# A change to a kernel

A Trainium2 kernel in raw Bass. Each change is traced through the code before it is run; then its result is given, and at the end why.

## The inputs

From the reference program:

~~~python
D_MODEL = 1024
BATCH = 1
SEQ = 256
DEPTH = 2
N_EVEN = (DEPTH + 1) // 2
N_ODD = DEPTH // 2
HEAD_DIM = 64
CONV_W = 3
A_W = D_MODEL // 2
B_W = D_MODEL - A_W
POOL_WINDOWS = (2, 4, 8, 16)
N_POOL = len(POOL_WINDOWS)
POOL_G = B_W // N_POOL
EV_IN_W = 3 * A_W + B_W
MIX_W = A_W + B_W
H_FOX = D_MODEL // (2 * HEAD_DIM)
H_MOBA = D_MODEL // (2 * HEAD_DIM)
H_ATT = H_FOX + H_MOBA
ATT_W = H_ATT * HEAD_DIM
OD_IN_W = 3 * ATT_W + H_FOX
ATTN_SCALE = HEAD_DIM ** -0.5
FOX_Q_BLOCK = 128
MOBA_BLOCK = 256
MOBA_TOPK = 3
MOBA_Q_CHUNK = 32
T5_BUCKETS = 32
T5_MAX_DIST = 128
FORGET_BIAS_INIT = 2.0
D_FF = 2816
RMS_EPS = 1e-6
GRID_W = 64
CTX_LEN = 256
N_MIXERS = 2
N_A = (DEPTH + 1) // 2
N_B = DEPTH // 2
MLA_HEADS = 8
QK_NOPE = 128
QK_ROPE = 64
V_DIM = 128
QK_DIM = QK_NOPE + QK_ROPE
Q_LORA = 384
KV_LORA = 256
ROPE_THETA = 10000.0
Q_BLOCK = 128
GM_CHUNK = 128
GM_GROUPS = 8
GM_HALF = 2 * D_MODEL
GM_GROUP_DIM = GM_HALF // GM_GROUPS
FFN_HIDDEN = 4 * D_MODEL
N_MOD = 6
def setup_inputs(seed=0):
    out = dict(first_inputs(seed))
    for name, value in second_inputs(seed + 1).items():
        if name != "x":
            out[name + "_2"] = value
    return out
def setup_inputs(seed=0):
    import zlib
    import numpy as np
    out = dict(_drawn_inputs(seed))
    spreads = {}
    factors = {'ffn_conv_b': 7.127,
     'ctx_2': 3.587,
     'norm_mix_g_2': 3.264,
     'mla_q_a_norm_2': 8.0,
     'mla_kv_a_norm_2': 8.0,
     'mla_q_norm_2': 8.0,
     'mla_k_norm_2': 8.0,
     'gm_ln_g_2': 5.544,
     'gm_ln_b_2': 24.295,
     'gm_bs_2': 5.722,
     'norm_ffn_g_2': 4.521}
    for name, (base, spread) in spreads.items():
        noise = np.random.default_rng([zlib.crc32(name.encode()), seed]).standard_normal(out[name].shape)
        drawn = base * np.exp(spread * noise) if base else spread * noise
        out[name] = jnp.asarray(drawn.astype(out[name].dtype))
    for name, factor in factors.items():
        out[name] = (out[name] * factor).astype(out[name].dtype)
    return out
~~~

## The kernel

This version passes the check below. Parts that the changes do not touch are left out, as marked.

~~~python
from contextlib import ExitStack
import concourse.bass as bass
from concourse import mybir
F32 = mybir.dt.float32
F32R = mybir.dt.float32r
ALU = mybir.AluOpType
ACT = mybir.ActivationFunctionType
AX = mybir.AxisListType
P = 128
S = 256
TT = S // P
D = 1024
KB = D // P
FF = 2816
FFB = FF // P
HID = 4096
GMH = 2048
EPS = 1e-6
SLOTS = 4
SLOT_W = 2048
HD = 64
HEADS = 16
FOX = 8
MH = 8
NOPE, ROPE, VD = 128, 64, 128
QKD = NOPE + ROPE
QL, KVL = 384, 256
# ... lines 28 to 36 left out
ROW = {}
# ... lines 38 to 43 left out
class Aff:
    def __init__(self, c, reg=None, k=0):
        self.c, self.reg, self.k = c, reg, k
    def __add__(self, n):
        return Aff(self.c + n, self.reg, self.k)
    def __sub__(self, n):
        return self + (-n)
    def __mul__(self, n):
        return Aff(self.c * n, self.reg, self.k * n)
def val(x):
    if not isinstance(x, Aff):
        return x
    return x.c if x.reg is None else x.reg * x.k + x.c
def build(nc, I, out):
    ctx = ExitStack()
    with ctx:
        def sb(name, shape, dt=F32):
            return ctx.enter_context(nc.sbuf_tensor(name, shape, dt))
        def sem(name):
            return ctx.enter_context(nc.semaphore(name))
# ... lines 64 to 70 stand in the diff
        acc = sb("acc", [P, 5, 1024])
        work = sb("work", [P, 7424])
        cst = sb("cst", [P, C_ALL])
# ... lines 74 to 79 left out
        wf = sb("wf", [P, KB, 8])
        zf = sb("zf", [P, 5, 16])
        rs = sb("rs", [P, 40])
# ... lines 83 to 89 stand in the diff
        causal = cst[:, C_MASK:C_MASK + P]
# ... lines 91 to 94 left out
        def wk(a, n):
            return work[:, a:a + n]
        hs = wk(0, 2048).rearrange("p (t d) -> p t d", t=TT)
        xf = wk(4096, 2048).rearrange("p (k t) -> p k t", k=KB)
        xn_hi3 = xn_hi[:, :].rearrange("p (k t) -> p k t", k=KB)
        xn_lo3 = xn_lo[:, :].rearrange("p (k t) -> p k t", k=KB)
# ... lines 101 to 104 left out
            return vec[:, c:c + 1]
# ... lines 106 to 111 stand in the diff
            v = kview(w)
            return lambda j: v[:, :, bass.ds(val(j * stride + c0), n)]
# ... lines 114 to 120 left out
        def add(src, kb, n, at=0):
# ... lines 122 to 130 left out
        T_POOL = len(width)
# ... lines 132 to 154 left out
        R_STEPS = HID // 256
# ... lines 156 to 172 left out
        T_QK = len(width)
# ... lines 174 to 180 left out
        T_ODO = len(width)
# ... lines 182 to 191 left out
        T_HEAD = len(width)
# ... lines 193 to 207 left out
        GM_STEPS = GMH // 256
        T_GM = add_paired(f_src(gm_w), t_src(I["gm_w_out_2"][0], 2), GM_STEPS)
        T_RELU1 = add_paired(*relu_sources(1), R_STEPS, I["ffn_w1_2"][1])
        N_TILES = len(width)
# ... lines 212 to 222 stand in the diff
        spare = width[T_HEAD]
# ... lines 224 to 226 left out
        la_qst = w_hi[s_r][:, spare + 512:spare + 768]
# ... lines 228 to 233 stand in the diff
        U_FFN1 = U_FFN0 + 16
        U_BC1 = U_FFN1 + 32
        U_RELU0 = U_BC1 + 3
        U_BC2 = U_RELU0 + 32
        U_GM = U_BC2 + 5
        U_RELU1 = U_GM + 8
        U_BC3 = U_RELU1 + 8
        stage = wk(6144, ROW_TILES * P).rearrange("p (r c) -> p r c", r=ROW_TILES)
        row_pieces, at = [], 0
        for name, n in ROWS:
            src = I[name]
            if name.endswith(("q_norm_2", "k_norm_2")):
                src = src[0:1, 0:P]
            else:
                while len(src.shape) > 1:
                    src = src.rearrange("a b -> (a b)") if len(src.shape) == 2 else src.rearrange("a b c -> (a b c)")
                src = src.rearrange("(r c) -> r c", c=P)
# ... lines 251 to 256 left out
        hi_done, lo_done, w_used = sem("hi_done"), sem("lo_done"), sem("w_used")
        side_full = [sem(f"side_full{i}") for i in range(SLOTS)]
        side_used = sem("side_used")
        in_h = [sem(f"in_h{t}") for t in range(TT)]
        part_hi, part_lo = sem("part_hi"), sem("part_lo")
        in_rows_b = sem("in_rows_b")
        first_rows = [x for x in row_pieces if x[0] == 0]
        later_rows = [x for x in row_pieces if x[0]]
        in_cst, in_rows, in_small = sem("in_cst"), sem("in_rows"), sem("in_small")
        vec_ps, vec_ready, cs_ready = sem("vec_ps"), sem("vec_ready"), sem("cs_ready")
        rb_ready, half_ready, rows_ps, rows_sb, rows_out = sem("rb_ready"), sem("half_ready"), sem("rows_ps"), sem("rows_sb"), sem("rows_out")
        bias_in, ctx_in = sem("bias_in"), sem("ctx_in")
        h_ready, sq_done, rstd_ready = sem("h_ready"), sem("sq_done"), sem("rstd_ready")
        hs_ready, xt_ps, xf_ready = sem("hs_ready"), sem("xt_ps"), sem("xf_ready")
        xn_ready = sem("xn_ready")
        fold_done, sel_ready, ada_ps, mod_ready = sem("fold_done"), sem("sel_ready"), sem("ada_ps"), sem("mod_ready")
        all_out = sem("all_out")
# ... lines 274 to 285 stand in the diff
                   "head_kv", "kqlo", "values", "a_rstd", "kn", "qpe", "kq_ps", "kq", "s_ps", "max", "exp", "p", "t_ps", "pt_a", "pt_d",
                   "o_ps", "ohi", "a_ready")
        GM = group("gm", "v", "sq", "rstd", "norm", "ws_in", "ws_ps", "ws", "bs_in", "u", "vs", "m_ps",
# ... lines 289 to 311 left out
        HEAD = {n: k for k, n in enumerate(["ev", "ffn0", "od", "ffn1", "relu0", "relu1"])}
# ... lines 313 to 329 left out
        def f_at(j, steps):
            if j < 3:
                return j
            return 2 * j - 1 if j < steps - 1 else 2 * j - 2
# ... lines 334 to 421 left out
        def _(act):
            def split(t):
                t = t if isinstance(t, Aff) else Aff(t)
                if t.c >= N_TILES:
                    return
                s, w = t.c % SLOTS, width[t.c]
                act.wait_ge(raw_full[s], val(Aff(landed[t.c], t.reg, t.k * 16 // SLOTS)))
                if t.c >= SLOTS:
                    act.wait_ge(w_used, val(t - (SLOTS - 1)))
                nc.scalar.activation(w_hi[s][:, 0:w], raw[s][:, 0:w], ACT.Copy).then_inc(hi_done, 1)
# ... lines 432 to 485 left out
            def head_copy(name, tile):
                k = HEAD[name]
                act.wait_ge(head_t, k + 1)
                nc.scalar.activation(wk(0, 512), ps[0][:, :], ACT.Copy).then_inc(head_cp, 1)
                act.wait_ge(w_used, tile + 2)
# ... lines 491 to 496 stand in the diff
                nc.scalar.activation(w_hi[t % SLOTS][:, 0:w], raw[t % SLOTS][:, 0:w], ACT.Copy).then_inc(part_hi, 1)
                nc.scalar.activation(w_hi[t % SLOTS][:, w:2 * w], raw[t % SLOTS][:, w:2 * w], ACT.Copy).then_inc(hi_done, 1)
# ... lines 499 to 588 left out
            norm("od", lambda b: col("mix_norm_g", 8 + b), late=(T_QK + 2, T_QK + 3))
# ... lines 590 to 600 stand in the diff
                if j == 3:
# ... lines 602 to 606 left out
            def at_exp(i):
                act.wait_ge(AT["max"], 2 * i + 2)
                s, c = at_sb[i % 4], 32 + 4 * (i % 4)
                src = s if i < FOX else at_bank(i)
# ... lines 611 to 760 left out
            split(T_WO + 4)
# ... lines 762 to 777 stand in the diff
                        split(f + 4)
# ... lines 779 to 791 stand in the diff
            norm("gm", lambda b: mod[:, 24 + b:25 + b], lambda b: mod[:, 16 + b:17 + b], late=(T_GMV + 2, T_GMV + 3))
            gm_v = wk(0, 4096).rearrange("p (t d) -> p t d", t=TT)
            for c in range(4):
                act.wait_ge(w_used, T_GMV + 2 * c + 2)
                for t in range(TT):
# ... lines 797 to 808 stand in the diff
                c = 512 * gm_slot(j)
                nc.scalar.activation(a_hi[:, c:c + 512], gm_t[par], ACT.Copy).then_inc(GM["ahi"], 1)
                if j < 2 or j == GM_STEPS - 1:
# ... lines 812 to 814 left out
            act.wait_ge(GM["ws"], 2)
# ... lines 816 to 848 left out
        la_kpe = acc[:, 2, 0:KT * ROPE].rearrange("p (t d) -> p t d", t=KT)
        la_rot = acc[:, 2, 256:256 + TT * ROPE].rearrange("p (t d) -> p t d", t=TT)
# ... lines 851 to 857 stand in the diff
        @block.vector
        def _(dve):
# ... lines 860 to 864 left out
            def split(t):
                t = t if isinstance(t, Aff) else Aff(t)
                if t.c >= N_TILES:
                    return
                s, w = t.c % SLOTS, width[t.c]
# ... lines 870 to 875 stand in the diff
                    c = RCOL[name] + t
                    nc.vector.tensor_scalar(hs[:, t, :], src[:, t, :], rstd[:, c:c + 1], None, ALU.mult).then_inc(hs_ready, 1)
# ... lines 878 to 917 left out
            def ada(s, slot, kb, also=None):
                s = s if isinstance(s, Aff) else Aff(s)
                tile = side[:, s.c % SLOTS, :]
                dve.wait_ge(side_full[s.c % SLOTS], val(Aff(16 * (s.c // SLOTS + 1), s.reg, s.k * 4)))
                if kb.reg is None and kb.c == 0:
                    if also is not None:
                        nc.vector.tensor_scalar(acc[:, also, :], tile, cs[:, 8:9], None, ALU.mult)
                    nc.vector.tensor_scalar(acc[:, slot, :], tile, cs[:, 0:1], None, ALU.mult).then_inc(side_used, 1)
                    return
                if also is not None:
                    nc.vector.scalar_tensor_tensor(acc[:, also, :], tile, cs[:, bass.ds(val(kb + 8), 1)], acc[:, also, :],
                                                   ALU.mult, ALU.add)
                nc.vector.scalar_tensor_tensor(acc[:, slot, :], tile, cs[:, bass.ds(val(kb), 1)], acc[:, slot, :],
                                               ALU.mult, ALU.add).then_inc(side_used, 1)
# ... lines 932 to 942 left out
            def shift_cols(dst, sums, layer, comp):
                return nc.vector.tensor_tensor(mod[:, dst:dst + 8], sums, bias_cols(layer, comp), ALU.add)
            def gain_cols(dst, sums, layer, comp, g):
                chain(shift_cols(dst, sums, layer, comp))
                return nc.vector.scalar_tensor_tensor(mod[:, dst:dst + 8], mod[:, dst:dst + 8], 1.0, g, ALU.add, ALU.mult)
# ... lines 948 to 1016 left out
                nc.vector.tensor_tensor(a_lo[:, c], ev_y, a_hi[:, c].bitcast(F32), ALU.subtract).then_inc(EV["a_ready"], 1)
# ... lines 1018 to 1045 left out
                    nc.vector.tensor_tensor(f_p, ps[bank + 1][:, :], f_s, ALU.mult).then_inc(g["prod"], 1)
# ... lines 1047 to 1049 left out
                    nc.vector.tensor_tensor(a_lo[:, c], f_p, a_hi[:, c].bitcast(F32), ALU.subtract).then_inc(g["a_ready"], 1)
# ... lines 1051 to 1100 left out
            def at_scores(i):
                dve.wait_ge(AT["s_ps"], i + 1)
                s, bank = at_sb[i % 4], at_bank(i)
                if i < FOX:
                    f = [zf[:, 4, 8 * t + i:8 * t + i + 1] for t in range(TT)]
                    nc.vector.scalar_tensor_tensor(s[:, 0:P], bank[:, 0:P], f[0], causal, ALU.add, ALU.add).then_inc(AT["s_sb"], 1)
                    nc.vector.tensor_scalar(s[:, P:2 * P], bank[:, P:2 * P], f[1], None, ALU.add).then_inc(AT["s_sb"], 1)
# ... lines 1108 to 1115 left out
            boundary("od", late=(T_QK + 2, T_QK + 3))
# ... lines 1117 to 1122 stand in the diff
                nc.vector.tensor_tensor(zf[:, 0, 8 * t:8 * t + 8], ps[7][:, 8 * t:8 * t + 8], bf[:, :], ALU.add).then_inc(AT["z"], 1)
            dve.wait_ge(AT["z"], 2)
            chain(nc.vector.tensor_scalar(zf[:, 2, :], zf[:, 0, :], 0.0, None, ALU.min))
# ... lines 1126 to 1143 stand in the diff
            dve.wait_ge(rows_out, 16)
            for i in range(4):
                at_scores(i)
            dve.wait_ge(ada_ps, 1)
# ... lines 1148 to 1152 left out
            gain_cols(24, sums[:, 8:16], 0, 1, g_mix).then_inc(mod_ready, 1)
# ... lines 1154 to 1330 left out
            g_mix1 = vec[:, ROW["norm_mix_g_2"] + 8:ROW["norm_mix_g_2"] + 16]
# ... lines 1332 to 1357 stand in the diff
                    step(Aff(j), j % 2, Aff(base + j), 2 if j == 2 else 0, Aff(0) if j == 2 else None)
# ... lines 1359 to 1363 left out
                for j in range(3 if n else 9, R_STEPS):
                    step(Aff(j), j % 2, Aff(base + f_at(j, R_STEPS)), 0 if j == 14 else 1, Aff(j - 2) if j <= 9 else None)
                    if n == 0 and 9 < j < 13:
                        fold((0, 1, 3)[j - 10], wk(0, 1024), wk(1024 + 32 * (j - 10), 32), 3 if j == 12 else None)
# ... lines 1368 to 1375 stand in the diff
                for t in range(TT):
                    dve.wait_ge(GM["v"], 2 * c + t + 1)
                    at = 40 + 24 * t + 6 * c
                    nc.vector.bn_stats(st[:, at:at + 6], gm_v[:, t, 512 * c:512 * c + 512]).then_inc(GM["sq"], 1)
# ... lines 1380 to 1382 left out
            dve.wait_ge(GM["ws_ps"], 1)
            for c in range(2):
                nc.vector.tensor_copy(gm_wst[:, 512 * c:512 * c + 512], ps[6 + c][:, :]).then_inc(GM["ws"], 1)
# ... lines 1386 to 1395 left out
            def gm_norm(q):
                vv = [gm_v[:, t, 512 * q:512 * q + 512] for t in range(TT)]
                units = [U_BC2 + 1 + 2 * (q // 2) + m for m in range(2)]
# ... lines 1399 to 1403 left out
                if q % 2:
                    last.then_inc(side_used, 1)
                    dve.wait_ge(side_used, units[0] + 1)
# ... lines 1407 to 1410 left out
                if q % 2:
                    last.then_inc(side_used, 1)
                    dve.wait_ge(side_used, units[1] + 1)
# ... lines 1414 to 1416 left out
            def gm_slice(j):
# ... lines 1418 to 1423 stand in the diff
                    .then_inc(GM["t"], 1)
                if j + 1 < GM_STEPS:
                    gm_slice(j + 1)
                if 2 <= j < GM_STEPS - 1:
# ... lines 1428 to 1434 stand in the diff
                if j == GM_STEPS - 1:
                    fold(0, acc[:, 1, :], wk(6656, 32), 4)
                if j < 2 or j == GM_STEPS - 1:
                    split(f + 4)
                if 3 <= j < 6:
                    for kb in range(3 * j - 9, min(3 * j - 6, KB)):
                        if kb:
                            dve.wait_ge(side_used, U_GM + kb)
# ... lines 1443 to 1453 stand in the diff
            gm_step(2)
# ... lines 1455 to 1459 left out
            def relu1_mods():
                dve.wait_ge(ada_ps, 7)
                gain_cols(40, ps[3][:, 0:8], 1, 4, g_ffn1).then_inc(mod_ready, 1)
# ... lines 1463 to 1468 left out
        def _(pe):
            def parts(s, c, n):
                return w_hi[s][:, c:c + n], w_lo[s][:, c:c + n]
            def f_tile(t, bank, fresh=None, mid=None):
                t = t if isinstance(t, Aff) else Aff(t)
                pe.wait_ge(lo_done, val(t + 1))
                for b in range(2):
                    o = ps[bank][:, b * S:b * S + S]
                    if b and mid is not None:
                        mid()
                    for k in range(KB):
                        if fresh is not None and b == 0 and k % 2 == 0:
                            pe.wait_ge(xn_ready, XN[fresh] + k // 2 + 1)
                        hi, lo = parts(t.c % SLOTS, k * 256 + b * P, P)
# ... lines 1483 to 1488 stand in the diff
                pe.wait_ge(lo_done, val(t + 1))
                cuts = [(c, min(512, n - c)) for c in range(0, n, 512)]
                for m, k in enumerate(blocks):
                    for tt in range(TT):
                        xh, xl = (y[:, k, tt * P:tt * P + P] for y in x)
                        begin, end = first and m == 0, last and m == len(blocks) - 1
# ... lines 1495 to 1504 left out
            def t_half(tiles, tt, bank, n, x, fresh=None, mid=None, free=True):
                for i, (t, blocks) in enumerate(tiles):
                    if tt == 0:
                        pe.wait_ge(lo_done, t + 1)
                    for m, k in enumerate(blocks):
                        if mid is not None and mid[0] == (i, m):
                            mid[1]()
                        if fresh is not None and k % 2 == 0:
                            pe.wait_ge(xn_ready, XN[fresh] + 4 * tt + k // 2 + 1)
                        xh, xl = (y[:, k, tt * P:tt * P + P] for y in x)
                        hi, lo = parts(t % SLOTS, m * n, n)
                        o = ps[bank][:, 0:n]
                        nc.tensor.matmul(o, xh, hi, start=i == 0 and m == 0, stop=False)
                        nc.tensor.matmul(o, xh, lo, start=False, stop=False)
                        last = nc.tensor.matmul(o, xl, hi, start=False, stop=i == len(tiles) - 1 and m == len(blocks) - 1)
                    if tt == 1 and free:
                        last.then_inc(w_used, 1)
                return last
# ... lines 1523 to 1555 left out
            def transposes(name, t):
                for c in range(2):
                    pe.wait_ge(hs_ready, HS[name] + 2 * t + c + 1)
                    for m in range(4):
                        b = 4 * c + m
                        last = nc.tensor.transpose(ps[bank_of(name, t, c)][:, m * P:m * P + P], hs[:, t, b * P:b * P + P], ident)
                    last.then_inc(xt_ps, 1)
# ... lines 1563 to 1596 left out
            def head_out(name):
                for tt in range(TT):
                    pe.wait_ge(head_cp, 2 * HEAD[name] + tt + 1)
                    for i in range(2):
                        for b in range(2):
                            c = 512 * tt + 256 * i + P * b
                            last = nc.tensor.transpose(ps[2 + i][:, b * S + tt * P:b * S + tt * P + P], wk(c, P), ident)
                last.then_inc(head_ps, 1)
            def fold_out(red, bank, c0=0):
                parts4 = red.rearrange("p (b m) -> p m b", m=4)
                n = parts4.shape[2]
                for m in range(4):
                    last = nc.tensor.matmul(ps[bank][32 * m:32 * m + 32, c0:c0 + n], sel, parts4[:, m, :], start=True, stop=True)
                return last
# ... lines 1611 to 1660 left out
            def gated(n, base, after):
# ... lines 1662 to 1690 left out
                pe.wait_ge(g["a_ready"], G_STEPS - 2)
                t_tile(base + 4 * G_STEPS - 6, (0, 1), False, False)
                if n == 1:
                    pe.wait_ge(g["prod"], G_STEPS)
                    norm("ctx")
                def ready(i):
                    pe.wait_ge(g["a_ready"], G_STEPS - 1 + i)
                t_tail([(base + 4 * G_STEPS - 5, (2, 3)), (base + 4 * G_STEPS - 4, (4, 5))], False, ready, after)
# ... lines 1699 to 1709 stand in the diff
                            last = nc.tensor.matmul(ps[7][:, 8 * t:8 * t + 8], xf[:, k, t * P:t * P + P], wf[:, k, :],
                                                    start=k == 0, stop=k == KB - 1)
# ... lines 1712 to 1721 left out
            def at_scores(i):
# ... lines 1723 to 1735 left out
                qk = [(at_bank(n), at_qk[HD * (n % 2):HD * (n % 2) + HD, n // 2, :], at_qk[HD * (n % 2):HD * (n % 2) + HD, 8 + n // 2, :])
# ... lines 1737 to 1758 left out
            def out_piece(tile, tt, blocks, begin=False, free=False):
                for m, k in blocks:
                    xh, xl = (y[:, k, tt * P:tt * P + P] for y in (a_hi3, a_lo3))
                    for x_part, w_part in ((xh, 0), (xh, 1), (xl, 0)):
                        for c in range(2):
                            w = parts(tile % SLOTS, m * D + 512 * c, 512)[w_part]
                            last = nc.tensor.matmul(ps[2 * tt + c][:, :], x_part, w,
# ... lines 1766 to 1776 stand in the diff
                if j == 1:
                    pe.wait_ge(sel_ready, 1)
                    pe.wait_ge(fold_done, 1)
                    pe.wait_ge(AT["s_sb"], 12)
                    fold_out(od_red, 3, 384).then_inc(ada_ps, 1)
            for i in range(0, HEADS, 2):
# ... lines 1783 to 1786 left out
                if i + 4 < HEADS:
# ... lines 1788 to 1796 stand in the diff
                at_sums(i)
            pe.wait_ge(lo_done, T_ODO + 2)
            out_piece(T_ODO + 1, 0, ((0, 2), (1, 3)))
            out_piece(T_ODO + 1, 1, ((0, 2), (1, 3)), free=True)
            def od_ready(i):
# ... lines 1802 to 1808 stand in the diff
                pe.wait_ge(LA["kscaled"], KT)
                for b in range(2):
                    for t in range(KT):
# ... lines 1812 to 1826 stand in the diff
            cqt = [y[:, 1024:1792].rearrange("p (k t) -> p k t", k=3) for y in (xn_hi, xn_lo)]
            def la_project(i, x, nk, tiles, base, n, where, fresh=None):
                for m in tiles:
                    for k in range(nk):
                        if fresh is not None and m == 0:
                            pe.wait_ge(LA["l_ready"], fresh + k)
                        hi, lo = parts((T_HEAD + i) % SLOTS, base + k * n, n)
# ... lines 1834 to 1938 left out
            def la_ready(i):
# ... lines 1940 to 1950 stand in the diff
                        w = base + 3
                    elif j.reg is None and j.c == R_STEPS - 3:
                        w = base + 2 * R_STEPS - 3
                    else:
                        w = j * 2 + (base + 2)
# ... lines 1956 to 1962 stand in the diff
# ... lines 1963 to 1966 left out
# ... lines 1967 to 1980 stand in the diff
            relu(0, T_RELU0, "gm")
            for c in range(4):
                if c == 2:
# ... lines 1984 to 1990 stand in the diff
                    for g in range(8):
                        last = nc.tensor.transpose(ps[6 + g // 4][:, (g % 4) * P:(g % 4) * P + P], gm_ws[:, g * P:g * P + P], ident)
# ... lines 1993 to 2000 stand in the diff
                    pe.wait_ge(GM["t"], j - 1)
# ... lines 2002 to 2006 left out
                last.then_inc(GM["m_ps"], 1)
            def gm_t_step(j):
                pe.wait_ge(GM["a_ready"], j + 1)
# ... lines 2010 to 2019 stand in the diff
            for j in range(3, 7):
                gm_u(j)
# ... lines 2022 to 2027 left out
            def gm_ready(i):
                pe.wait_ge(GM["a_ready"], GM_STEPS - 1 + i)
            def gm_columns():
                pe.wait_ge(fold_done, 4)
# ... lines 2032 to 2221 left out
~~~

## The check

Each version is built for the chip and then run in the instruction-level simulator with its race detector on. The run must end, and the outputs must be finite and agree with the reference within bounds. A version can fail by a data race, a semaphore race, a deadlock, NaN or inf, wrong values, a read of memory that it has not written, or a refusal by the build. The simulator fills memory that was never written with NaN and refuses most reads of bytes that still belong to an earlier tile.

## Change 1, to the kernel above

~~~diff
--- before.py
+++ after.py
@@ -64,7 +64,9 @@
         raw = [sb(f"raw{i}", [P, SLOT_W]) for i in range(SLOTS)]
         w_hi = [sb(f"w_hi{i}", [P, SLOT_W], F32R) for i in range(SLOTS)]
         w_lo = [sb(f"w_lo{i}", [P, SLOT_W], F32R) for i in range(SLOTS)]
-        xn_hi, xn_lo = sb("xn_hi", [P, KB * S], F32R), sb("xn_lo", [P, KB * S], F32R)
+        xn = sb("xn", [P, 2 * KB * S], F32R)
+        xn_hi, xn_lo = xn[:, 0:KB * S], xn[:, KB * S:]
+        xn_both = xn[:, :].rearrange("p (c k t) -> p k c t", c=2, k=KB)
         a_hi, a_lo = sb("a_hi", [P, KB * S], F32R), sb("a_lo", [P, KB * S], F32R)
         h = sb("h", [P, TT, D])
         side = sb("side", [P, SLOTS, 1024])
@@ -83,7 +85,8 @@
         rstd = sb("rstd", [P, 40])
         half = sb("half", [P, 8])
         rel = sb("rel", [33, 8])
-        ps = [ctx.enter_context(nc.psum_tensor(f"ps{i}", [P, 512], F32)) for i in range(8)]
+        banks = ctx.enter_context(nc.psum_tensor("ps", [P, 8 * 512], F32))
+        ps = [banks[:, 512 * i:512 * i + 512] for i in range(8)]
         ident = cst[:, C_ID:C_ID + P]
         tri_ones = cst[:, C_U:C_U + 2 * P]
         ones = cst[:, C_U + P:C_U + 2 * P]
@@ -106,6 +109,11 @@
         def vcol(name, n):
             return vec[:, bass.ds(val(n + ROW[name]), 1)]
         scratch = nc.dram_tensor("bias_rows", (8, 512), F32, kind="Internal").ap()
+        def wide(bank):
+            v = banks[:, 512 * bank:512 * bank + 1024].rearrange("p (b c t) -> p b c t", b=2, c=2)
+            return v[:, :, 0, :], v[:, :, 1, :]
+        def pair(x):
+            return x.rearrange("p (b t) -> p b t", b=2)
         def kview(w):
             return w.rearrange("(k p) n -> p k n", p=P)
         def f_src(w, c0=0, stride=256, n=256):
@@ -212,11 +220,11 @@
         at_sb = [wk(6144, 384), wk(6528, 384), acc[:, 4, 0:384], acc[:, 4, 384:768]]
         at_pt = [wk(6912, 384), acc[:, 3, 640:1024]]
         def at_bank(i):
-            return ps[(i + 2) % 4]
+            return ps[i % 4]
         def at_out_bank(i):
             return ps[4 + i // 2 % 2]
         def at_pt_bank(i):
-            return ps[i if i < 2 else 6 + i % 2]
+            return ps[2 + i if i < 2 else 6 + i % 2]
         gate_row = a_hi[:, 1024:1408]
         pick = a_lo[:, 1024:2048].rearrange("p (h q) -> p h q", h=FOX)
         s_k, s_r = (T_HEAD + 3) % SLOTS, (T_HEAD + 2) % SLOTS
@@ -228,6 +236,10 @@
         la_red = wk(3072, 64)
         od_red = wk(6912, 128)
         GM_BANK = [0, 2, 6, 4]
+        GM_WIDE = 6
+        J_QK, J_RELU0 = 0, 6
+        J_GM = J_RELU0 + R_STEPS - 2
+        J_RELU1 = J_GM + GM_WIDE
         LOOP0, LOOP1 = 2, 8
         TRIPS = (LOOP1 - LOOP0) // 2
         U_FFN0 = 0
@@ -274,12 +286,13 @@
         q_done = sem("q_done")
         head_t, head_cp, head_ps = sem("head_t"), sem("head_cp"), sem("head_ps")
         dve_step, pool_step = sem("dve_step"), sem("pool_step")
+        low_out, join_done = sem("low_out"), sem("join_done")
         def group(prefix, *names):
             return {n: sem(f"{prefix}_{n}") for n in names}
         EV = group("ev", "gate", "prod", "tap2", "tap1", "conv", "y", "yhi", "a_ready", "pin", "pool", "phi",
                    "pool_ready", "pool_a", "ybf", "ybhi")
         FFN = [group(f"ffn{n}", "a0", "tap", "conv", "silu", "prod", "ahi", "a_ready") for n in range(2)]
-        RELU = [group(f"relu{n}", "relu", "sq", "ahi", "a_ready") for n in range(2)]
+        RELU = [group(f"relu{n}", "sq", "ahi", "a_ready") for n in range(2)]
         AT = group("at", "qk", "v_sb", "v_act", "z_ps", "z", "nabs", "ez", "ln", "neg", "f_ps", "f", "sel", "s_ps", "s_sb",
                    "max", "exp", "p", "t_ps", "pt", "o_ps", "ohi", "a_ready")
         LA = group("la", "kv_sb", "q_sb", "ksq", "qsq", "psq", "krstd", "qrstd", "kscaled", "qscaled", "lt_ps", "lxf", "l_ready", "a_ps", "a_sq",
@@ -491,6 +504,8 @@
                 nc.scalar.activation(wk(512, 512), ps[1][:, :], ACT.Copy).then_inc(head_cp, 1)
             def ev_gain(b):
                 return col("mix_norm_g", b)
+            def low_copy(dst, bank):
+                nc.scalar.activation(pair(dst), wide(bank)[1], ACT.Copy).then_inc(low_out, 1)
             def split_parts(t):
                 act.wait_ge(raw_full[t % SLOTS], landed[t])
                 w = width[t] // 2
@@ -590,11 +605,15 @@
             head_copy("od", T_QK)
             act.wait_ge(head_ps, HEAD["od"] + 1)
             for j in range(8):
-                if j >= 2:
+                if j < 2:
+                    nc.scalar.activation(wk(512 * j, 512), ps[2 + j][:, :], ACT.Copy, scale=HD ** -0.5).then_inc(AT["qk"], 1)
+                else:
                     act.wait_ge(w_used, T_QK + j + 1)
-                nc.scalar.activation(wk(512 * j, 512), ps[(j - 2) % 4][:, :], ACT.Copy, scale=HD ** -0.5 if j < 4 else 1.0)\
-                    .then_inc(AT["qk"], 1)
+                    low_copy(wk(512 * j, 512), 2 * (j % 2))
                 split(T_QK + j + 4)
+                if 2 <= j < 4:
+                    act.wait_ge(join_done, J_QK + j - 1)
+                    nc.scalar.activation(wk(512 * j, 512), wk(512 * j, 512), ACT.Copy, scale=HD ** -0.5).then_inc(AT["qk"], 1)
                 if j == 2:
                     act.wait_ge(sel_ready, 1)
                     nc.scalar.activation(pick, sel[:, 0:FOX].unsqueeze(2).to_broadcast([P, FOX, P]), ACT.Copy).then_inc(AT["sel"], 1)
@@ -762,16 +781,21 @@
             split(T_WO + 5)
             r_r, r_s = wk(6144, 512), [wk(2048 + 512 * m, 512) for m in range(2)]
             def relu(n, base):
-                g = RELU[n]
-                def step(j, par, f, bank, more):
+                g, joins = RELU[n], J_RELU1 if n else J_RELU0
+                def step(j, par, f, more):
                     if j.c < 2:
                         act.wait_ge(head_ps, HEAD[f"relu{n}"] + 1)
+                        src = ps[2 + j.c][:, :]
                     else:
                         act.wait_ge(w_used, val(f + 1))
-                    nc.scalar.activation(r_r, ps[bank][:, :], ACT.Relu).then_inc(g["relu"], 1)
-                    if j.c >= 2:
+                        low_copy(r_r, 2 * par)
                         split(f + 4)
-                    act.wait_ge(g["sq"], val(j + 1))
+                        act.wait_ge(join_done, val(j + (joins - 1)))
+                        src = r_r
+                    nc.scalar.activation(r_r, src, ACT.Relu).then_inc(g["sq"], 1)
+                    act.wait_ge(g["sq"], val(j * 2 + 1))
+                    nc.scalar.activation(r_s[par], r_r, ACT.Square).then_inc(g["sq"], 1)
+                    act.wait_ge(g["sq"], val(j * 2 + 2))
                     c = 512 * a_slot(j, par)
                     nc.scalar.activation(a_hi[:, c:c + 512], r_s[par], ACT.Copy).then_inc(g["ahi"], 1)
                     if j.c < 2:
@@ -779,13 +803,13 @@
                     for m in range(more):
                         split(f + 5 + m)
                 for j in range(3):
-                    step(Aff(j), j % 2, Aff(base + j), (2, 3, 0)[j], 2 if j == 2 else 0)
+                    step(Aff(j), j % 2, Aff(base + j), 2 if j == 2 else 0)
                 with act.Fori(0, 5) as i:
                     for m in range(2):
                         j = Aff(3 + m, i, 2)
-                        step(j, 1 - m, j * 2 + (base - 1), 1 - m, 1)
+                        step(j, 1 - m, j * 2 + (base - 1), 1)
                 for j in range(13, R_STEPS):
-                    step(Aff(j), j % 2, Aff(base + f_at(j, R_STEPS)), j % 2, (1, 0, 1)[j - 13])
+                    step(Aff(j), j % 2, Aff(base + f_at(j, R_STEPS)), (1, 0, 1)[j - 13])
             norm("relu0", lambda b: mod[:, 40 + b:41 + b], lambda b: mod[:, 32 + b:33 + b], late=(T_RELU0 + 2, T_RELU0 + 3))
             head_copy("relu0", T_RELU0)
             relu(0, T_RELU0)
@@ -797,12 +821,17 @@
                     nc.scalar.activation(gm_v[:, t, 512 * c:512 * c + 512], ps[GM_BANK[c] + t][:, :], ACT.Gelu).then_inc(GM["v"], 1)
                 split(T_GMV + 2 * c + 4)
                 split(T_GMV + 2 * c + 5)
-            gm_u = wk(6144, 512)
+            gm_u = [wk(6144 + 512 * m, 512) for m in range(2)]
             gm_t = [acc[:, 4, 512 * m:512 * m + 512] for m in range(2)]
             def gm_step(j):
                 f, par = T_GM + f_at(j, GM_STEPS), j % 2
-                act.wait_ge(w_used, f + 1)
-                nc.scalar.activation(gm_u, ps[par][:, :], ACT.Gelu).then_inc(GM["u"], 1)
+                if j < GM_WIDE:
+                    act.wait_ge(w_used, f + 1)
+                    low_copy(gm_u[par], 6 if j == 1 else 0)
+                    act.wait_ge(join_done, J_GM + j + 1)
+                else:
+                    act.wait_ge(w_used, f + 1)
+                nc.scalar.activation(gm_u[par], gm_u[par] if j < GM_WIDE else ps[par][:, :], ACT.Gelu).then_inc(GM["u"], 1)
                 if 2 <= j < GM_STEPS - 1:
                     split(f + 4)
                 act.wait_ge(GM["prod"], j + 1)
@@ -851,7 +880,7 @@
         r_r, r_s = wk(6144, 512), [wk(2048 + 512 * m, 512) for m in range(2)]
         gm_v = wk(0, 4096).rearrange("p (t d) -> p t d", t=TT)
         gm_bs, gm_wst, gm_ws = wk(4096, 1024), wk(5120, 1024), wk(6144, 1024)
-        gm_u = wk(6144, 512)
+        gm_u = [wk(6144 + 512 * m, 512) for m in range(2)]
         gm_t = [acc[:, 4, 512 * m:512 * m + 512] for m in range(2)]
         gm_vs = acc[:, 3, 0:512].rearrange("p (t c) -> p t c", t=TT)
         SEG = [(0, P), (P, 3 * P)]
@@ -870,6 +899,9 @@
                 dve.wait_ge(hi_done, val(t + 1))
                 nc.vector.tensor_tensor(w_lo[s][:, 0:w], raw[s][:, 0:w], w_hi[s][:, 0:w].bitcast(F32), ALU.subtract)\
                     .then_inc(lo_done, 1)
+            def join(x, bank, count):
+                dve.wait_ge(low_out, val(count))
+                nc.vector.tensor_tensor(pair(x), wide(bank)[0], pair(x), ALU.add).then_inc(join_done, 1)
             def scale(name, src):
                 for t in range(TT):
                     dve.wait_ge(rstd_ready, 2 * RSTD[name] + t + 1)
@@ -1117,6 +1149,9 @@
             nc.vector.tensor_reduce(sel, ident.rearrange("p (g r) -> p r g", g=4), AX.X, ALU.add).then_inc(sel_ready, 1)
             split(T_QK + 4)
             split(T_QK + 5)
+            def at_join(j):
+                join(wk(512 * j, 512), 2 * (j % 2), J_QK + j - 1)
+            at_join(2)
             dve.wait_ge(in_small, 16 * 5)
             dve.wait_ge(AT["z_ps"], 1)
             for t in range(TT):
@@ -1126,18 +1161,23 @@
             nc.vector.scalar_tensor_tensor(zf[:, 1, :], zf[:, 2, :], 2.0, zf[:, 0, :], ALU.mult, ALU.subtract).then_inc(AT["nabs"], 1)
             fold(0, wk(4096, 1024), od_red[:, 0:32])
             split(T_QK + 6)
+            at_join(3)
             fold(1, wk(4096, 1024), od_red[:, 32:64])
             split(T_QK + 7)
+            at_join(4)
             dve.wait_ge(AT["ln"], 1)
             nc.vector.tensor_tensor(zf[:, 3, :], zf[:, 1, :], zf[:, 2, :], ALU.subtract).then_inc(AT["neg"], 1)
             chain(nc.vector.memset(gate_row.bitcast(F32), 0.0))
+            at_join(5)
             dve.wait_ge(AT["f_ps"], 1)
             nc.vector.tensor_scalar(zf[:, 4, :], ps[6][:, 0:16], -1.0, None, ALU.mult)
             at_gate_rows()
             split(T_QK + 8)
             fold(2, wk(4096, 1024), od_red[:, 64:96])
+            at_join(6)
             split(T_QK + 9)
             fold(3, wk(4096, 1024), od_red[:, 96:128], 1)
+            at_join(7)
             for j in range(6, 8):
                 split(T_QK + j + 4)
             dve.wait_ge(AT["f"], 1)
@@ -1332,26 +1372,25 @@
             g_ffn1 = vec[:, ROW["norm_ffn_g_2"] + 8:ROW["norm_ffn_g_2"] + 16]
             def relu0_mods():
                 dve.wait_ge(ada_ps, 6)
-                shift_cols(16, ps[3][:, 0:8], 1, 0)
-                shift_cols(32, ps[3][:, 16:24], 1, 3)
-                gain_cols(24, ps[3][:, 8:16], 1, 1, g_mix1).then_inc(mod_ready, 1)
+                shift_cols(16, ps[0][:, 0:8], 1, 0)
+                shift_cols(32, ps[0][:, 16:24], 1, 3)
+                gain_cols(24, ps[0][:, 8:16], 1, 1, g_mix1).then_inc(mod_ready, 1)
             def relu(n, base):
-                g = RELU[n]
+                g, joins = RELU[n], J_RELU1 if n else J_RELU0
                 def step(j, par, f, more, kb=None):
-                    dve.wait_ge(g["relu"], val(j + 1))
-                    nc.vector.tensor_tensor(r_s[par], r_r, r_r, ALU.mult).then_inc(g["sq"], 1)
                     if j.c >= 2:
-                        split(f + 4)
+                        join(r_r, 2 * par, j + (joins - 1))
+                    units = []
+                    if kb is not None:
+                        units = [(kb * 4 + (U_RELU0 + c), c) for c in range(4)] if n == 0 else [(kb + U_RELU1, 1)]
+                    for unit, slot in units[:2]:
+                        ada(unit, slot, kb)
                     dve.wait_ge(g["ahi"], val(j + 1))
                     c = slice(a_slot(j, par) * 512, a_slot(j, par) * 512 + 512)
                     nc.vector.tensor_tensor(a_lo[:, c], r_s[par], a_hi[:, c].bitcast(F32), ALU.subtract).then_inc(g["a_ready"], 1)
-                    if j.c < 2:
-                        split(f + 4)
-                    if kb is not None and n == 0:
-                        for c in range(4):
-                            ada(kb * 4 + (U_RELU0 + c), c, kb)
-                    if kb is not None and n == 1:
-                        ada(kb + U_RELU1, 1, kb)
+                    split(f + 4)
+                    for unit, slot in units[2:]:
+                        ada(unit, slot, kb)
                     for m in range(more):
                         split(f + 5 + m)
                 for j in range(3):
@@ -1368,8 +1407,8 @@
                     if j == 13:
                         dve.wait_ge(ada_ps, 8 if n else 5)
                         gate_rows(1 if n else 2, (2, 3), U_BC3 if n else U_BC2)
-                    if n == 0 and j == 14:
-                        relu0_mods()
+                if n == 0:
+                    relu0_mods()
             relu(0, T_RELU0)
             boundary("gm", acc[:, 4, :], late=(T_GMV + 2, T_GMV + 3))
             def gm_stats(c):
@@ -1418,6 +1457,8 @@
                 return nc.vector.tensor_copy(gm_vs, gm_v[:, :, j * 256:j * 256 + 256]).then_inc(GM["vs"], 1)
             def gm_step(j):
                 f, par = T_GM + f_at(j, GM_STEPS), j % 2
+                if 2 <= j < GM_WIDE:
+                    gm_join(j)
                 dve.wait_ge(GM["m_ps"], j + 1)
                 nc.vector.tensor_tensor(gm_t[par].rearrange("p (b q) -> p b q", b=4), ps[2 + par][:, :].rearrange("p (b q) -> p b q", b=4),
                                         gm_bs[:, j * P:j * P + P].unsqueeze(1).to_broadcast([P, 4, P]), ALU.add)\
@@ -1428,7 +1469,7 @@
                     split(f + 4)
                 dve.wait_ge(GM["t"], j + 1)
                 dve.wait_ge(GM["u"], j + 1)
-                nc.vector.tensor_tensor(gm_t[par], gm_t[par], gm_u, ALU.mult).then_inc(GM["prod"], 1)
+                nc.vector.tensor_tensor(gm_t[par], gm_t[par], gm_u[par], ALU.mult).then_inc(GM["prod"], 1)
                 dve.wait_ge(GM["ahi"], j + 1)
                 c = slice(512 * gm_slot(j), 512 * gm_slot(j) + 512)
                 nc.vector.tensor_tensor(a_lo[:, c], gm_t[par], a_hi[:, c].bitcast(F32), ALU.subtract).then_inc(GM["a_ready"], 1)
@@ -1443,11 +1484,15 @@
                         ada(U_GM + kb, 0, Aff(kb))
                 for m in range(gm_more(j)):
                     split(f + 5 + m)
+            def gm_join(j):
+                join(gm_u[j % 2], 6 if j == 1 else 0, J_GM + j + 1)
             gm_slice(0)
             split(T_GM + 2)
+            gm_join(0)
             split(T_GM + 3)
             dve.wait_ge(GM["bs_in"], 16)
             gm_step(0)
+            gm_join(1)
             gm_norm(1)
             gm_step(1)
             gm_norm(2)
@@ -1483,6 +1528,18 @@
                         nc.tensor.matmul(o, hi, xn_hi3[:, k, :], start=k == 0, stop=False)
                         nc.tensor.matmul(o, hi, xn_lo3[:, k, :], start=False, stop=False)
                         last = nc.tensor.matmul(o, lo, xn_hi3[:, k, :], start=False, stop=k == KB - 1)
+                last.then_inc(w_used, 1)
+            def f_wide(t, bank, mid=None):
+                t = t if isinstance(t, Aff) else Aff(t)
+                pe.wait_ge(lo_done, val(t + 1))
+                for b in range(2):
+                    o = ps[bank + b]
+                    if b and mid is not None:
+                        mid()
+                    for k in range(KB):
+                        hi, lo = parts(t.c % SLOTS, k * 256 + b * P, P)
+                        nc.tensor.matmul(o[:, :].rearrange("p (c t) -> p c t", c=2), hi, xn_both[:, k], start=k == 0, stop=False)
+                        last = nc.tensor.matmul(o[:, 0:S], lo, xn_hi3[:, k, :], start=False, stop=k == KB - 1)
                 last.then_inc(w_used, 1)
             def t_tile(t, blocks, first, last, x=(a_hi3, a_lo3), free=True, bank0=4, n=D, done=None):
                 t = t if isinstance(t, Aff) else Aff(t)
@@ -1699,11 +1756,13 @@
             gated(0, T_FFN0, "od")
             head("od", T_QK)
             for j in range(2, 8):
-                if j < 4:
-                    pe.wait_ge(head_cp, 2 * HEAD["od"] + j - 1)
+                if j == 2:
+                    pe.wait_ge(head_cp, 2 * HEAD["od"] + 1)
+                elif j == 3:
+                    pe.wait_ge(AT["qk"], 2)
                 else:
-                    pe.wait_ge(AT["qk"], j - 3)
-                f_tile(T_QK + j, (j - 2) % 4, mid=(lambda: head_out("od")) if j == 2 else None)
+                    pe.wait_ge(join_done, J_QK + j - 3)
+                f_wide(T_QK + j, 2 * (j % 2), mid=(lambda: head_out("od")) if j == 2 else None)
                 if j == 2:
                     for t in range(TT):
                         for k in range(KB):
@@ -1766,11 +1825,12 @@
                                                     start=begin and m == 0 and x_part is xh and w_part == 0, stop=False)
                 if free:
                     last.then_inc(w_used, 1)
-            pe.wait_ge(AT["qk"], 6)
+            pe.wait_ge(AT["qk"], 4)
+            pe.wait_ge(join_done, J_QK + 5)
             pe.wait_ge(AT["f"], 1)
             pe.wait_ge(AT["sel"], 1)
             at_scores(0)
-            pe.wait_ge(AT["qk"], 8)
+            pe.wait_ge(join_done, J_QK + 6)
             at_scores(2)
             for j in range(4):
                 t_tile(T_V + j, (2 * j, 2 * j + 1), j == 0, j == 3, x=(xn_hi3, xn_lo3))
@@ -1788,9 +1848,9 @@
                     at_scores(i + 4)
                 elif i == 12:
                     pe.wait_ge(lo_done, T_ODO + 1)
-                    out_piece(T_ODO, 1, ((0, 0), (1, 1)), begin=True)
+                    out_piece(T_ODO, 0, ((0, 0), (1, 1)), begin=True)
                 else:
-                    out_piece(T_ODO, 0, ((0, 0), (1, 1)), begin=True, free=True)
+                    out_piece(T_ODO, 1, ((0, 0), (1, 1)), begin=True, free=True)
                 if i == 0:
                     pe.wait_ge(AT["v_sb"], 2)
                     pe.wait_ge(AT["v_act"], 2)
@@ -1802,7 +1862,7 @@
                 pe.wait_ge(AT["a_ready"], HEADS // 2)
             t_tail([(T_ODO + 2, (4, 5)), (T_ODO + 3, (6, 7))], False, od_ready, "ffn1", bank0=0)
             gated(1, T_FFN1, None)
-            xn = (xn_hi3, xn_lo3)
+            xn_parts = (xn_hi3, xn_lo3)
             kv_tiles = [(T_LA, range(4)), (T_LA + 1, range(4, 8))]
             q_tiles = [(T_LA + 2, range(4)), (T_LA + 3, range(4, 8))]
             def latent_kv():
@@ -1812,15 +1872,15 @@
                         last = nc.tensor.transpose(ps[4 + b][:, t * P:t * P + P], kva[:, t, b * P:b * P + P], ident)
                 last.then_inc(LA["lt_ps"], 1)
             pe.wait_ge(xn_ready, XN["ctx"] + 4)
-            t_half(kv_tiles, 0, 0, KVL + ROPE, xn, mid=((1, 2), lambda: transposes("lat", 0))).then_inc(LA["a_ps"], 1)
-            t_half(kv_tiles, 1, 1, KVL + ROPE, xn, free=False).then_inc(LA["a_ps"], 1)
+            t_half(kv_tiles, 0, 0, KVL + ROPE, xn_parts, mid=((1, 2), lambda: transposes("lat", 0))).then_inc(LA["a_ps"], 1)
+            t_half(kv_tiles, 1, 1, KVL + ROPE, xn_parts, free=False).then_inc(LA["a_ps"], 1)
             pe.wait_ge(fold_done, 2)
             fold_out(la_red, 3).then_inc(ada_ps, 1)
-            t_half(kv_tiles, 0, 7, KVL + ROPE, xn, "lat", ((1, 1), lambda: transposes("lat", 1))).then_inc(LA["a_ps"], 1)
+            t_half(kv_tiles, 0, 7, KVL + ROPE, xn_parts, "lat", ((1, 1), lambda: transposes("lat", 1))).then_inc(LA["a_ps"], 1)
             pe.wait_ge(LA["kv_sb"], 2)
-            t_half(q_tiles, 0, 1, QL, xn).then_inc(LA["a_ps"], 1)
-            t_half(kv_tiles, 1, 0, KVL + ROPE, xn, "lat")
-            t_half(q_tiles, 1, 2, QL, xn, mid=((1, 2), latent_kv))
+            t_half(q_tiles, 0, 1, QL, xn_parts).then_inc(LA["a_ps"], 1)
+            t_half(kv_tiles, 1, 0, KVL + ROPE, xn_parts, "lat")
+            t_half(q_tiles, 1, 2, QL, xn_parts, mid=((1, 2), latent_kv))
             pe.wait_ge(LA["lxf"], 2)
             rows(0, (4, 5)).then_inc(ada_ps, 1)
             ckv = [y[:, 0:1024].rearrange("p (k t) -> p k t", k=2) for y in (xn_hi, xn_lo)]
@@ -1940,11 +2000,11 @@
                 pe.wait_ge(LA["a_ready"], MH - 1 + i)
             t_tail([(T_WO + 2, (4, 5)), (T_WO + 3, (6, 7))], False, la_ready, "relu0", bank0=0)
             def relu(n, base, after):
-                g = RELU[n]
+                g, joins = RELU[n], J_RELU1 if n else J_RELU0
                 name = f"relu{n}"
                 def f_step(j, par):
-                    pe.wait_ge(g["relu"], val(j - 1))
-                    f_tile(j * 2 + (base - 1) if j.reg is not None else base + f_at(j.c, R_STEPS), par)
+                    pe.wait_ge(g["sq"], val(j * 2 - 3))
+                    f_wide(j * 2 + (base - 1) if j.reg is not None else base + f_at(j.c, R_STEPS), 2 * par)
                 def t_step(j, slot, first=False):
                     pe.wait_ge(g["a_ready"], val(j + 1))
                     if j.reg is None and j.c == 0:
@@ -1956,7 +2016,7 @@
                     t_tile(w, (2 * slot, 2 * slot + 1), first, False)
                 head(name, base)
                 pe.wait_ge(head_cp, 2 * HEAD[name] + 1)
-                f_tile(base + 2, 0, mid=lambda: head_out(name))
+                f_wide(base + 2, 0, mid=lambda: head_out(name))
                 t_step(Aff(0), 2, first=True)
                 t_step(Aff(1), 1)
                 with pe.Fori(0, 5) as i:
@@ -1967,14 +2027,16 @@
                 f_step(Aff(13), 1)
                 t_step(Aff(12), 0)
                 pe.wait_ge(side_used, U_BC3 if n else U_BC2)
+                pe.wait_ge(join_done, joins + 12)
                 rows(1 if n else 2, (2, 3)).then_inc(ada_ps, 1)
                 f_step(Aff(14), 0)
-                if n == 0:
-                    pe.wait_ge(side_used, U_BC2 + 1)
-                    pe.wait_ge(fold_done, 3)
-                    fold_out(wk(1024, 96), 3).then_inc(ada_ps, 1)
+                pe.wait_ge(side_used, (U_BC3 if n else U_BC2) + 1)
                 f_step(Aff(15), 1)
                 t_step(Aff(13), 1)
+                if n == 0:
+                    pe.wait_ge(fold_done, 3)
+                    pe.wait_ge(join_done, joins + 13)
+                    fold_out(wk(1024, 96), 0).then_inc(ada_ps, 1)
                 def ready(i):
                     pe.wait_ge(g["a_ready"], R_STEPS - 1 + i)
                 t_tail([(base + 2 * R_STEPS - 2, (0, 1)), (base + 2 * R_STEPS - 1, (4, 5))], False, ready, after)
@@ -1984,7 +2046,7 @@
                     pe.wait_ge(GM["ws"], 2)
                 tiles = [(T_GMV + 2 * c + m, range(4 * m, 4 * m + 4)) for m in range(2)]
                 for tt in range(TT):
-                    t_half(tiles, tt, GM_BANK[c] + tt, 512, xn, "gm" if c == 0 else None,
+                    t_half(tiles, tt, GM_BANK[c] + tt, 512, xn_parts, "gm" if c == 0 else None,
                            ((1, 2), lambda: transposes("gm", 1)) if c == 0 and tt == 0 else None)
                 if c == 0:
                     pe.wait_ge(GM["ws_in"], 16)
@@ -1993,8 +2055,11 @@
                     last.then_inc(GM["ws_ps"], 1)
             def gm_u(j):
                 if j >= 2:
-                    pe.wait_ge(GM["u"], j - 1)
-                f_tile(T_GM + f_at(j, GM_STEPS), j % 2)
+                    pe.wait_ge(join_done, J_GM + (1 if j == 2 else min(j, GM_WIDE)))
+                if j < GM_WIDE:
+                    f_wide(T_GM + f_at(j, GM_STEPS), 6 if j == 1 else 0)
+                else:
+                    f_tile(T_GM + f_at(j, GM_STEPS), j % 2)
             def gm_mix(j):
                 pe.wait_ge(GM["vs"], j + 1)
                 if j >= 2:
@@ -2010,10 +2075,12 @@
                 t_tile(T_GM + t_at(j, GM_STEPS), (2 * gm_slot(j), 2 * gm_slot(j) + 1), j == 0, False)
             pe.wait_ge(GM["v"], 4)
             gm_u(0)
+            pe.wait_ge(GM["v"], 6)
             gm_u(1)
             gm_mix(0)
             gm_u(2)
             gm_mix(1)
+            pe.wait_ge(join_done, J_GM + 2)
             gm_t_step(0)
             gm_mix(2)
             gm_t_step(1)
~~~

### Trace

1. Hunks in order.
- `xn_hi`/`xn_lo` become halves of one tensor `xn`, with view `xn_both`.
- Eight PSUM tensors become `banks`, [P, 4096] F32; `wide` and `pair` are views.
- `at_bank` and the early `at_pt_bank` rotate by two.
- Constants `GM_WIDE`, `J_*`; semaphores `low_out`, `join_done`; `RELU["relu"]` goes.
- ACT: `low_copy`, the QK loop, relu with its own Square, gm with two `gm_u` buffers.
- DVE: `join`, `at_join`, relu without the square, `relu0_mods` on bank 0 after the loop, `gm_join`.
- PE: `f_wide`, changed waits, output pieces swapped, rename `xn_parts`.

2. Layout of `f_wide`. `xn_both[:, k]` is [P, 2, 256]: high part, then low part, 2048 columns apart. The output is one bank of 512 fp32, the legal maximum. Columns 0:256 get hi·xn_hi, columns 256:512 get hi·xn_lo, and `lo·xn_hi` adds to 0:256. The k = 0 wide matmul has `start` and covers the bank, so all later writes accumulate. No matmul with `stop=True` writes columns 256:512; the Trainium skill's PSUM page says last_mm has no observable effect on hardware. `wide(bank)` splits 1024 columns as (b c t), so the sum lands at `b*256+t`, as `f_tile` did.

3. Operands. `low_copy` reads fp32 PSUM on ACT and writes SBUF. `join` has one PSUM input and one SBUF input, within the one-PSUM-input rule. `banks` is 4096 × 4 = 16384 bytes, exactly the partition. `join` waits for `low_out`, so ACT and DVE do not meet in one bank.

4. Counts. QK joins j = 2..7: 6, so relu0 starts at 6. Relu joins 2..15: 14, so `J_GM` = 20. GM joins 0..5: 6, so `J_RELU1` = 26. The waits `J_QK + j - 1`, `joins + j - 1` and `J_GM + j + 1` are each the ordinal of their join. Both counters keep this order on their engines.

5. QK banks. Tile 2 writes banks 0,1 after head_cp (the second inside `head_out`). Tile 3 writes 2,3 after `AT["qk"]` >= 2, both head reads. Tile 4 needs join 1 (tile 2), tile 7 needs 4 (tile 5). `at_scores(0)` in banks 0,1 waits for five joins (tile 6); `at_scores(2)` in 2,3 waits for six (tile 7). Query tiles 2,3 are scaled in place after their join, giving qk = 4.

6. QK deadlock? ACT j=2 issues `low_copy` and `split(T_QK + 6)`, then waits for join 1. DVE before `at_join(2)` needs only splits T_QK+4 and +5, already issued by ACT. `at_join(3)` follows nabs, which ACT's later work may need, and ACT j=3's copy precedes its extra block. `at_join(4)` stands before `neg`. Were PE to wait for `neg` before tile 4, a cycle would close; the gate matmul's place is left out.

7. Attention banks. Scores 2,3 now use banks 2,3, and the transposes of heads 0,1 use 2,3: the old pattern rotated. At i=12, scores 14,15 occupy 2,3, so `out_piece` for tt=0 takes 0,1 first; correct. `fold_out(od_red, 3, 384)` stayed in bank 3 and waits for s_sb 12, covering all four score heads. Does the transpose of head 1, now also in bank 3, meet DVE's reads of `sums`? The writer of `AT["p"]` is left out. If DVE makes p after the printed mods, its order closes this; the place cannot be decided from print.

8. Relu first trips. ACT step 0 reads ps[2] (sq 1), squares (sq 2); step 1 reads ps[3] (sq 3). PE `f_step(3)` writes 2,3 after sq >= 3. `f_step(4)` waits sq >= 5, step 2's Relu, which follows join 2, so 0,1 are free. A middle trip j=8 waits 13 = Relu of step 6. j=15 waits 27 = Relu of step 13.

9. `r_r`: `low_copy` of j follows the wait sq >= 2(j-1)+2, so the last Square has read it. `r_s[par]`: ACT now writes what DVE's subtraction of j-2 reads. For j >= 2, ACT waits join j, which DVE issues after that subtraction. DVE's queue is strict FIFO and a next op waits for the pipe to empty. The first two steps have no earlier relu reader.

10. Moved splits. DVE `split(f + 4)` now follows the subtraction, which waits for ACT's ahi. ACT issues that copy after join j, needing no later lo_done. `f_step(j+1)` needs tile f+2, split by step j-1's f+4,f+5. At j=2, `split(base + 7)` needs t_step(0), which needs only a_ready 1. No cycle.

11. Relu tail. `rows` in 2,3 waits `joins + 12`, join 13. `f_step(15)` reuses 2,3 after side_used U+1; `gate_rows` is left out, yet the removed wait `U_BC2 + 1` guarded bank 3 from the same reader. DVE reaches `gate_rows` right after step 13, before needing tile 14, so nothing circles. The fold goes to bank 0 after `joins + 13`, join 14. `relu0_mods` reads it after step 15; `f_step(15)` is issued before the fold. The `hs` writes that lead to later transposes come after the mods on DVE.

12. GM banks. gm_v c0,c1 use 0..3 (v 4), c2 uses 6,7 (v 6). u(0) takes 0,1; u(1) takes 6,7 after v 6; u(2) waits join 0. u(3) waits three joins, u(5) five, u(6) six. Mixes use 2,3. `gm_t_step(0)` writes 4..7 after two joins, which free 6,7; its a_ready wait puts ACT past the reads of 4,5.

13. GM order. DVE join 0 needs only ACT's copy 0; DVE step 0 needs mix 0, issued after u(1). Join 1 needs ACT step 1, after prod 1 and ahi 1 of step 0. PE waits join 1 only after mix 1, whose vs 2 comes in DVE step 0. No cycle.

14. `gm_u[1]` = wk 6656..7167 overlaps the old `gm_ws`, closed by `act.wait_ge(GM["ws"], 2)`. It also overlaps the fold output wk(6656,32): step 7's product reads `gm_u[1]` first, then DVE folds, and no ACT write follows. ACT reuses each half after `GM["prod"]`. The rename to `xn_parts` reaches every printed user.

15. Weighing. The printed counts, banks and buffer reuse all agree. The residual risks are step 7's bank 3 and step 6's unseen gate matmul. The riskiest new access shown is ACT's Square into `r_s[par]`, closed by `act.wait_ge(join_done, val(j + (joins - 1)))`. The forecast is a pass; a data race would be the next candidate.

Verdict before the run: it passes the check (chance of passing: 77 in 100).

### Result

The version failed with a data race.

~~~text
RaceCondition: Single-core race (core 0)
READ(acc) without proper synchronization with prior op WRITE(acc) which is DVE instruction #1123, but this READ is only synchronized with DVE instructions through #1122.
Prior Instruction I-4278 : DVE TensorScalarPtr wait:S[side_full0]>=400 out=[dt.float32@acc_set+1024:[[5120, 128], [1, 1024]]] in=[dt.float32@side_set:[[4096, 128], [1, 1024]], dt.float32@cs_set:[[16, 128], [1, 1]]] op0=AluOpType.mult reverse0=False op1=AluOpType.bypass reverse1=False apply_transpose=False is_tensor_scalar_addr=False is_scalar_tensor_tensor=False is_tensor_tensor_scan=False negate_second_output=False  update:S[side_used]++1
Current Instruction I-4290 : DVE TensorScalarPtr wait:S[side_full1]>=400 out=[dt.float32@acc_set+1024:[[5120, 128], [1, 1024]]] in=[dt.float32@side_set+1024:[[4096, 128], [1, 1024]], dt.float32@cs_set+1:[[16, 128], [1, 1]], dt.float32@acc_set+1024:[[5120, 128], [1, 1024]]] op0=AluOpType.mult reverse0=False op1=AluOpType.add reverse1=False apply_transpose=False is_tensor_scalar_addr=False is_scalar_tensor_tensor=True is_tensor_tensor_scan=False negate_second_output=False  update:S[side_used]++1
~~~

## Trying a fix

Both instructions are DVE: I-4278 (#1123) writes `acc[:, 1, :]`; I-4290 reads it, synchronized only through #1122. Their waits, `side_full0` and `side_full1` at 400, fit units 96 and 97, `U_RELU1` and the next: `ada` for kb 0 and 1 in relu 1. Step 2 issues join (#1122), `ada` (#1123), then waits `ahi` >= 3, which carries only that join. Step 3 joins and calls `ada` before its `ahi` wait. The removed `sq` round trip and the loop over `units[:2]` set this off. Relu 0 returns to each slot four units later, likely ordered by the side refill. Relu 1's unit must follow the `ahi` wait, which carries its own step's join, later than the previous `ada`; the late loop is there already and needs no semaphore.

~~~diff
--- before.py
+++ after.py
@@ -1384,5 +1384,5 @@
                     if kb is not None:
                         units = [(kb * 4 + (U_RELU0 + c), c) for c in range(4)] if n == 0 else [(kb + U_RELU1, 1)]
-                    for unit, slot in units[:2]:
+                    for unit, slot in units[:2 - 2 * n]:
                         ada(unit, slot, kb)
                     dve.wait_ge(g["ahi"], val(j + 1))
@@ -1390,5 +1390,5 @@
                     nc.vector.tensor_tensor(a_lo[:, c], r_s[par], a_hi[:, c].bitcast(F32), ALU.subtract).then_inc(g["a_ready"], 1)
                     split(f + 4)
-                    for unit, slot in units[2:]:
+                    for unit, slot in units[2 - 2 * n:]:
                         ada(unit, slot, kb)
                     for m in range(more):
~~~

For n = 1 the early slice is empty and the late one holds the unit, so each accumulate follows an `ahi` that waited for a join issued after the previous accumulate. Relu 0 keeps its slices, and the counts stay. The PE needs all eight units only for `rows` after tile 13, so no cycle appears. The unseen remainder is relu 1's tail, chiefly the new wait for `U_BC3 + 1`; relu 0's tail, of the same form, was passed. Chance of passing: 87 in 100.

The patched version passed the check.

The run confirms the order for relu 1, whose accumulate follows the `ahi` wait again, and it shows relu 1's tail with `U_BC3 + 1` passing; the patched version was not run on a chip. It cures the fault and gives up relu 1's early `ada`, kb 0 included, though kb 0 reads no earlier sum. Relu 0 keeps its early pair; that a side refill orders it rests on left-out lines. The removed `sq` round trip did not set the fault off, as the section above says: the patch leaves it removed, and the join that `ahi` waits for carries the proof once `ada` follows that wait.

## Why change 1 failed

The rule is that a DVE instruction reading what an earlier one wrote needs a wait or an explicit drain that proves that write complete; program order is not that proof. Before the change the square stood on DVE after the previous `ada`, and `sq` and `ahi` carried the proof. The change put relu 1's `ada` ahead of its step's `ahi` wait, where no wait yet proves the previous `ada` complete.

The messages supply the rule. The Trainium skill's VectorE page also denies that DRAIN makes same-engine read-after-write safe, but measured that one intervening DVE op removes the staleness. A subtraction, splits and a join intervene here, so only the checker likely objects.

The trace in hindsight. Step 10 stopped short. It covered "Moved splits" in the DVE relu step and looked only for a deadlock; no step visited the moved `for unit, slot in units[:2]`, and step 1 did not list that move. Step 15 was therefore wrong to forecast a pass, to name only steps 6 and 7 as residual risks, and to call ACT's Square into `r_s[par]` the riskiest new access.

The printed `ada` reads and writes `acc[:, slot, :]` with no wait on its own earlier result. Asking what ordered one `ada` after the last before the change would have led to the `ahi` wait that `ada` now precedes. Asking it for n = 0 and n = 1 apart would have shown that only n = 1 meets one acc slot through changing side slots.

Step 9 leaned on "a next op waits for the pipe to empty", which the VectorE page calls a gap and not a visibility fence. Its conclusion drew no report, since join j, for which ACT waits, stands after that subtraction. Step 7's open question about bank 3 applies equally to the patched version, which leaves those lines alone, so it was no failure of this check.

To carry over. When a DVE op that reads an earlier DVE result, such as an accumulation, is moved above a cross-engine wait, or the op feeding that wait leaves DVE, find which wait now proves the earlier write complete. Check this for each loop variant, since slot rotation may order one and not the other.
